# A change to a kernel

A Trainium2 kernel in raw Bass. Each change is traced through the code before it is run; then its result is given, and at the end why.

## The inputs

From the reference program:

~~~python
D_MODEL = 1024
BATCH = 1
SEQ = 1024
DEPTH = 2
N_MIXERS = 2
N_MLA = (DEPTH + 1) // 2
N_LRU = DEPTH // 2
MLA_HEADS = 8
QK_NOPE_DIM = 128
QK_ROPE_DIM = 64
V_HEAD_DIM = 128
Q_LORA_RANK = 384
KV_LORA_RANK = 256
ROPE_THETA = 10000.0
Q_BLOCK = 128
ATTN_SCALE = 1.0 / math.sqrt(QK_NOPE_DIM + QK_ROPE_DIM)
LRU_WIDTH = D_MODEL
LRU_BLOCKS = 8
LRU_BLOCK_SIZE = LRU_WIDTH // LRU_BLOCKS
CONV_WIDTH = 4
LRU_C = 8.0
FFN_HIDDEN = 4 * D_MODEL
NORM_EPS = 1e-6
kernel_name = "hybrid_mla_rglru_sandwich_trunk"
_drawn_inputs = setup_inputs
def setup_inputs(seed: int = 0) -> dict:
    key = jax.random.key(seed)
    ks = jax.random.split(key, 24)
    f32 = jnp.float32
    def nrm(k, shape, fan_in):
        return jax.random.normal(k, shape, f32) * (fan_in ** -0.5)
    def gain(k, shape):
        return 1.0 + 0.05 * jax.random.normal(k, shape, f32)
    x = jax.random.normal(ks[0], (BATCH, SEQ, D_MODEL), f32)
    positions = jnp.broadcast_to(jnp.arange(SEQ, dtype=jnp.int32), (BATCH, SEQ))
    mla_in = Q_LORA_RANK + KV_LORA_RANK + QK_ROPE_DIM
    u = jax.random.uniform(ks[14], (N_LRU, LRU_WIDTH), f32, 0.9, 0.999)
    s0 = u ** (1.0 / LRU_C)
    lam = jnp.log(s0) - jnp.log1p(-s0)
    return {
        "x": x,
        "positions": positions,
        "mix_pre_norm": gain(ks[1], (DEPTH, D_MODEL)),
        "mix_post_norm": gain(ks[2], (DEPTH, D_MODEL)),
        "ffn_pre_norm": gain(ks[3], (DEPTH, D_MODEL)),
        "ffn_post_norm": gain(ks[4], (DEPTH, D_MODEL)),
        "mla_w_in": nrm(ks[5], (N_MLA, D_MODEL, mla_in), D_MODEL),
        "mla_q_norm": gain(ks[6], (N_MLA, Q_LORA_RANK)),
        "mla_kv_norm": gain(ks[7], (N_MLA, KV_LORA_RANK)),
        "mla_w_uq": nrm(ks[8], (N_MLA, Q_LORA_RANK, MLA_HEADS * (QK_NOPE_DIM + QK_ROPE_DIM)), Q_LORA_RANK),
        "mla_w_ukv": nrm(ks[9], (N_MLA, KV_LORA_RANK, MLA_HEADS * (QK_NOPE_DIM + V_HEAD_DIM)), KV_LORA_RANK),
        "mla_w_o": nrm(ks[10], (N_MLA, MLA_HEADS * V_HEAD_DIM, D_MODEL), MLA_HEADS * V_HEAD_DIM),
        "lru_w_in": nrm(ks[11], (N_LRU, D_MODEL, 2 * LRU_WIDTH), D_MODEL),
        "lru_conv_w": nrm(ks[12], (N_LRU, CONV_WIDTH, LRU_WIDTH), CONV_WIDTH),
        "lru_conv_b": 0.01 * jax.random.normal(ks[13], (N_LRU, LRU_WIDTH), f32),
        "lru_w_a": nrm(ks[15], (N_LRU, LRU_BLOCKS, LRU_BLOCK_SIZE, LRU_BLOCK_SIZE), LRU_BLOCK_SIZE),
        "lru_b_a": 0.01 * jax.random.normal(ks[16], (N_LRU, LRU_WIDTH), f32),
        "lru_w_x": nrm(ks[17], (N_LRU, LRU_BLOCKS, LRU_BLOCK_SIZE, LRU_BLOCK_SIZE), LRU_BLOCK_SIZE),
        "lru_b_x": 0.01 * jax.random.normal(ks[18], (N_LRU, LRU_WIDTH), f32),
        "lru_lambda": lam,
        "lru_w_out": nrm(ks[19], (N_LRU, LRU_WIDTH, D_MODEL), LRU_WIDTH),
        "ffn_w_up": nrm(ks[20], (DEPTH, D_MODEL, FFN_HIDDEN), D_MODEL),
        "ffn_w_down": nrm(ks[21], (DEPTH, FFN_HIDDEN, D_MODEL), FFN_HIDDEN),
    }
def setup_inputs(seed=0):
    import zlib
    import numpy as np
    out = dict(_drawn_inputs(seed))
    spreads = {}
    factors = {'lru_conv_b': 4.212, 'lru_b_a': 63.146, 'lru_b_x': 24.706}
    for name, (base, spread) in spreads.items():
        noise = np.random.default_rng([zlib.crc32(name.encode()), seed]).standard_normal(out[name].shape)
        drawn = base * np.exp(spread * noise) if base else spread * noise
        out[name] = __import__('jax').numpy.asarray(drawn.astype(out[name].dtype))
    for name, factor in factors.items():
        out[name] = (out[name] * factor).astype(out[name].dtype)
    return out
~~~

## The kernel

This version passes the check below. Parts that the changes do not touch are left out, as marked.

~~~python
from collections import namedtuple
from contextlib import ExitStack
import numpy as np
import concourse.bass as bass
from concourse import mybir
F32 = mybir.dt.float32
F32R = mybir.dt.float32r
BF16 = mybir.dt.bfloat16
I32 = mybir.dt.int32
ACT = mybir.ActivationFunctionType
ALU = mybir.AluOpType
AX = mybir.AxisListType
P = 128
D = 1024
SEQ = 1024
TB = SEQ // P
KT = D // P
HALF = 512
# ... lines 19 to 21 left out
QRANK, KVRANK = 384, 256
QK, KK = QRANK // P, KVRANK // P
# ... lines 24 to 26 left out
GH = 4
# ... lines 28 to 31 left out
FFN = 4 * D
FG = 4
MLP_GROUPS = FFN // P // FG
CONV = 4
CH = D // P
LRU_C = 8.0
VEC_IN = CONV + 4
VEC = VEC_IN + 2
KB = 1024
AT_HT = 7 * KB
AT_S = AT_HT + 64 * KB
AT_RAW = AT_S + 32 * KB
AT_W = AT_RAW + 16 * KB
def inverse_frequencies():
    return (ROPE_THETA ** (-np.arange(0, ROPE, 2) / ROPE)).astype(np.float32)
def trunk(nc, x, positions, inv_freq, gains, qkv_gain, w_in_q, w_in_kv, w_heads, w_rope, w_o,
# ... lines 48 to 51 left out
    with ExitStack() as ctx:
        def sems(stage, *names):
            return namedtuple(stage, names)(*(ctx.enter_context(nc.semaphore(f"{stage}_{n}")) for n in names))
        xs = [nc.dram_tensor(f"x_after_{n}", (TB, P, D), F32, kind="Internal").ap() for n in range(3)]
        ps = ctx.enter_context(nc.psum_tensor("ps", [P, 8, HALF], F32))
# ... lines 57 to 69 left out
        hth = at("hth", [KT, SEQ], F32R, AT_HT)
        htl = at("htl", [KT, SEQ], F32R, AT_HT + 32 * KB)
        raw = at("raw", [4, D], F32, AT_RAW)
        rows = at("rows", [TB, D], F32, AT_S)
        gain0 = at("gain0", [D], F32, AT_W + 82 * KB)
        GAIN = 2
        xt = at("xt", [2, D], F32, AT_W + 80 * KB)
        def f32(ap):
            return ap.bitcast(F32)
        def three_passes(pe, dst, wh, wl, xh, xl, first, last):
            pe.matmul(dst, wh, xh, start=first, stop=False)
            pe.matmul(dst, wh, xl, start=False, stop=False)
            return pe.matmul(dst, wl, xh, start=False, stop=last)
        E = sems("end", "x_in0", "x_in1", "gain_in", "y_ready", "ss_y", "var_y", "rstd_y", "scaled", "x_new", "ss_x", "var_x",
                 "rstd_x", "hn", "turned", "ht_hi", "ht_lo", "x_out0", "x_out1")
        X_IN = sems("input", *(f"block{tb}" for tb in range(TB)))
        def pre(n, k):
            return TB * n + k
        def post(n, k):
            return TB * (n - 1) + k
# ... lines 90 to 101 left out
        def end_loads(sp, n):
            if n == 0:
                sp.dma_start(rows[:, 0, :], x_src[0][0]).then_inc(x_loaded(0, 0)[0], 16)
                sp.dma_start(gain0[:], gains[0:1, :].partition_broadcast(P)).then_inc(E.gain_in, 16)
                for tb in range(1, TB):
                    if tb <= 3:
                        mla_in_loads(sp, [tb - 1])
                    sp.dma_start(rows[:, tb, :], x_src[0][tb]).then_inc(x_loaded(0, tb)[0], 16)
                    if tb == 3:
                        mla_in_small(sp)
                        mla_in_loads(sp, [3])
                return
# ... lines 114 to 119 stand in the diff
            for tb in range(TB):
                sp.wait_ge(E.x_new, post(n, tb + 1))
                sp.dma_start(x_dst[n][tb], xt[:, tb % 2, :]).then_inc(x_stored(n, tb)[0], 16)
                if tb + 2 < TB:
                    sp.wait_ge(*x_stored(n, tb))
                    if n < 4:
                        sp.wait_ge(E.hn, pre(n, tb + 1))
                    sp.dma_start(xt[:, tb % 2, :], x_src[n][tb + 2]).then_inc(x_loaded(n, tb + 2)[0], 16)
# ... lines 128 to 132 left out
        def turned_banks(n, tb):
            bank = tb % 2 * 2 + (0 if n > 0 and tb >= TB - 2 else 4)
            return psf[:, bank * HALF:bank * HALF + D]
        def end_scalar(act, n, step, copies):
            if step < TB and n > 0:
                if copies:
                    act.wait_ge(copies, step + 1)
                    act.activation(rows[:, step, :], psf[:, step % 2 * D:step % 2 * D + D], ACT.Copy).then_inc(E.y_ready, 1)
                act.wait_ge(E.y_ready, post(n, step + 1))
                act.wait_ge(E.ss_x, pre(min(n, 3), max(0, step - 1)) if n < 4 else pre(3, TB))
                act.wait_ge(E.ss_y, post(n, step))
# ... lines 144 to 146 left out
            if 0 <= tb < TB and n < 4:
                if n > 0:
                    act.wait_ge(E.x_new, post(n, tb + 1))
# ... lines 150 to 154 left out
                if n > 0:
                    act.wait_ge(E.ss_y, post(n, min(step + 1, TB)))
# ... lines 157 to 159 left out
            if 0 <= tb < TB and n < 4:
                act.wait_ge(E.turned, pre(n, tb + 1))
                src = turned_banks(n, tb).rearrange("p (f t) -> p f t", f=KT)
                act.activation(hth[:, :, tb * P:(tb + 1) * P], src, ACT.Copy).then_inc(E.ht_hi, 1)
        def end_gpsimd(pool, n, step):
            if step < TB and n > 0:
                col = slice(step, step + 1)
                pool.wait_ge(E.ss_y, post(n, step + 1))
                pool.tensor_scalar(stat[:, 1, n, col], stat[:, 0, n, col], 1.0 / D, NORM_EPS, ALU.mult, ALU.add).then_inc(E.var_y, 1)
                pool.wait_ge(E.var_y, post(n, step + 1))
                pool.tensor_tensor(stat[:, 2, n, col], stat[:, 1, n, col], power[:], ALU.pow).then_inc(E.rstd_y, 1)
            tb = step - 1
            if 0 <= tb < TB:
                col = slice(tb, tb + 1)
                if n < 4:
                    pool.wait_ge(E.ss_x, pre(n, tb + 1))
                    pool.tensor_scalar(stat[:, 4, n, col], stat[:, 3, n, col], 1.0 / D, NORM_EPS, ALU.mult, ALU.add).then_inc(E.var_x, 1)
# ... lines 177 to 179 left out
            if n > 0 and tb < DVE_SUMS:
                pool.wait_ge(*x_loaded(n, tb))
                pool.wait_ge(E.scaled, post(n, tb + 1))
                pool.tensor_tensor(xt[:, tb % 2, :], xt[:, tb % 2, :], rows[:, tb, :], ALU.add).then_inc(E.x_new, 1)
        def end_vector(dve, n, step):
            tb = step
            if tb < TB and n > 0:
                if tb == 0:
                    dve.wait_ge(E.gain_in, gains_loaded(n))
                dve.wait_ge(E.rstd_y, post(n, tb + 1))
                dve.scalar_tensor_tensor(out=rows[:, tb, :], in0=rows[:, tb, :], scalar=stat[:, 2, n, tb:tb + 1],
                                         in1=raw[:, GAIN, :], op0=ALU.mult, op1=ALU.mult).then_inc(E.scaled, 1)
                if tb >= DVE_SUMS:
                    dve.wait_ge(*x_loaded(n, tb))
                    dve.wait_ge(E.scaled, post(n, tb + 1))
                    dve.wait_ge(E.x_new, post(n, tb))
                    dve.tensor_tensor(xt[:, tb % 2, :], xt[:, tb % 2, :], rows[:, tb, :], ALU.add).then_inc(E.x_new, 1)
            tb = step - 1
            if 0 <= tb < TB and n < 4:
# ... lines 199 to 202 left out
                else:
                    dve.wait_ge(E.x_new, post(n, tb + 1))
                dve.wait_ge(E.rstd_x, pre(n, tb + 1))
                dve.scalar_tensor_tensor(out=rows[:, tb, :], in0=x_block(n, tb), scalar=stat[:, 5, n, tb:tb + 1],
                                         in1=gain0[:] if n == 0 else raw[:, GAIN + 1, :], op0=ALU.mult, op1=ALU.mult).then_inc(E.hn, 1)
            tb = step - 2
            if 0 <= tb < TB and n < 4:
                dve.wait_ge(E.ht_hi, pre(n, tb + 1))
                src = turned_banks(n, tb).rearrange("p (f t) -> p f t", f=KT)
                dst = slice(tb * P, (tb + 1) * P)
                dve.tensor_tensor(htl[:, :, dst], src, f32(hth[:, :, dst]), ALU.subtract).then_inc(E.ht_lo, 1)
        def end_tensor(pe, n, tb):
# ... lines 215 to 217 left out
            if n > 0 and tb >= TB - 2:
                pe.wait_ge(E.y_ready, post(n, tb + 1))
            elif tb >= 2:
                pe.wait_ge(E.ht_lo, pre(n, tb - 1))
            dst = turned_banks(n, tb)
            for f in range(KT):
                mm = pe.transpose(dst[:, f * P:(f + 1) * P], rows[:, tb, f * P:(f + 1) * P], ident[:])
            mm.then_inc(E.turned, 1)
# ... lines 226 to 233 left out
        aT = at("aT", [KT * SEQ], F32, AT_S)
        wo_h = [at(f"wo_h{k}", [D], F32R, AT_W + 8 * KB * k) for k in range(KT)]
        wo_l = [at(f"wo_l{k}", [D], F32R, AT_W + 8 * KB * k + 4 * KB) for k in range(KT)]
        PROJ = {n: sems(f"proj{n}", "raw_in0", "raw_in1", "raw_in2", "raw_in3", "w_hi", "w_lo", "a_hi", "a_lo", "y_done")
                for n in (1, 3)}
        def proj_loads(sp, n, w, chunks):
            q = PROJ[n]
            for k in chunks:
                if k >= 4:
                    sp.wait_ge(q.w_lo, k - 3)
                sp.dma_start(raw[:, k % 4, :], w[k]).then_inc((q.raw_in0, q.raw_in1, q.raw_in2, q.raw_in3)[k % 4], 16)
        def proj_scalar(act, n, w_free, w_free_count, a_done, a_count):
            q = PROJ[n]
            act.wait_ge(w_free, w_free_count)
            for k in range(KT):
                act.wait_ge((q.raw_in0, q.raw_in1, q.raw_in2, q.raw_in3)[k % 4], 16 * (k // 4 + 1))
# ... lines 250 to 282 stand in the diff
        dn_h = at("dn_h", [FG, D], F32R, AT_W + 32 * KB)
        dn_l = at("dn_l", [FG, D], F32R, AT_W + 48 * KB)
        up_h = [at(f"up_h{s}", [KT, P], F32R, AT_W + (72 - 8 * s) * KB) for s in range(2)]
        up_l = [at(f"up_l{s}", [KT, P], F32R, AT_W + (76 - 8 * s) * KB) for s in range(2)]
        relu = at("relu", [2, HALF], F32, AT_W + 80 * KB)
        squared = at("squared", [2, HALF], F32, AT_W + 84 * KB)
        MLP = {n: sems(f"mlp{n}", "raw_in0", "raw_in1", "raw_in2", "raw_in3", "w_hi", "w_lo", "up_done", "relu", "sq",
                       "u_hi", "u_lo", "down_done", "y_sum") for n in (2, 4)}
        SLOT = {("up", 0): 0, ("up", 1): 1, ("down", 0): 2, ("down", 1): 3,
                ("up", 2): 0, ("down", 2): 1, ("up", 3): 2, ("down", 3): 3}
        def mlp_loads_first(sp, n, layer, kinds):
            q = MLP[n]
            if "up" in kinds:
                sp.dma_start(raw[:, 0, :], w_up[layer, 0]).then_inc(q.raw_in0, 16)
                sp.dma_start(raw[:, 1, :], w_up[layer, 1]).then_inc(q.raw_in1, 16)
            if "down" in kinds:
                sp.dma_start(raw[:, 2, :], w_down[layer, 0]).then_inc(q.raw_in2, 16)
                sp.dma_start(raw[:, 3, :], w_down[layer, 1]).then_inc(q.raw_in3, 16)
        SPLITS = [("down", 0), ("down", 1), ("up", 2), ("down", 2), ("up", 3), ("down", 3), ("up", 4), ("up", 5)]
        UP_ORDER = [(0, 0), (1, 0), (0, 1), (1, 1), (2, 0), (2, 1), (3, 0), (3, 1)]
        def mlp_sync(sp, n, layer):
            q = MLP[n]
            ins = (q.raw_in0, q.raw_in1, q.raw_in2, q.raw_in3)
            def load(src, row, slot, split_before):
                sp.wait_ge(q.w_lo, split_before)
                sp.dma_start(raw[:, slot, :], src[layer, row]).then_inc(ins[slot], 16)
            def group(g, last):
                rows_ = [sp.snap(g * FG + i) for i in range(2, FG + 2)] if not isinstance(g, int) else [g * FG + i for i in range(2, FG + 2)]
# ... lines 311 to 314 left out
                if not last:
# ... lines 316 to 319 left out
            with sp.Fori(0, MLP_GROUPS - 1) as g:
                group(g, False)
            group(MLP_GROUPS - 1, True)
        def mlp_chunk(n, g, kind, i):
            slot = SLOT[kind, i % FG]
            early = (kind, i) in (("down", 0), ("down", 1))
            arrived = 32 * g + (16 if early else 32 if i < FG else 48)
# ... lines 327 to 331 left out
        def split_hi(act, q, chunk):
            slot, arrived, hi, lo = chunk
            act.wait_ge((q.raw_in0, q.raw_in1, q.raw_in2, q.raw_in3)[slot], arrived)
            act.activation(hi, raw[:, slot, 0:hi.shape[1]], ACT.Copy).then_inc(q.w_hi, 1)
        def split_lo(dve, q, chunk, count):
            slot, arrived, hi, lo = chunk
            dve.wait_ge(q.w_hi, count)
            dve.tensor_tensor(lo, raw[:, slot, 0:hi.shape[1]], f32(hi), ALU.subtract).then_inc(q.w_lo, 1)
        def mlp_scalar(act, n):
            q = MLP[n]
            def evacuate(g, *numbers):
                for i in numbers:
# ... lines 344 to 347 left out
                    act.activation(relu[:, i % 2, :], ps[:, 4 + i % 4, :], ACT.Relu).then_inc(q.relu, 1)
                    act.wait_ge(q.relu, 8 * g + i + 1)
                    act.activation(u_h[:, ft, half * HALF:(half + 1) * HALF], relu[:, i % 2, :], ACT.Square).then_inc(q.u_hi, 1)
# ... lines 351 to 371 left out
        def mlp_vector(dve, n, early):
            q = MLP[n]
            def evacuate(g, *numbers):
                for i in numbers:
                    ft, half = UP_ORDER[i]
                    cut = slice(half * HALF, (half + 1) * HALF)
                    dve.wait_ge(q.sq, 8 * g + i + 1)
                    dve.wait_ge(q.u_hi, 8 * g + i + 1)
                    dve.tensor_tensor(u_l[:, ft, cut], squared[:, i % 2, :], f32(u_h[:, ft, cut]), ALU.subtract).then_inc(q.u_lo, 1)
# ... lines 381 to 405 left out
            dve.wait_ge(q.y_sum, 1 + TB * (MLP_GROUPS - 1))
# ... lines 407 to 412 left out
        def mlp_gpsimd(pool, n):
# ... lines 414 to 416 left out
            def group(g):
                for i in range(2 * FG):
                    pool.wait_ge(q.relu, 8 * g + i + 1)
                    if i >= 2:
                        pool.wait_ge(q.u_lo, 8 * g + i - 1)
# ... lines 422 to 425 left out
        def mlp_up(pe, n, g, i):
# ... lines 427 to 432 left out
            pe.wait_ge(q.w_lo, 8 * g + (1, 2, 5, 7)[ft])
            if i >= 4:
                pe.wait_ge(q.relu, 8 * g + i - 3)
            for k in range(KT):
                mm = three_passes(pe, ps[:, 4 + i % 4, :], up_h[ft % 2][:, k, :], up_l[ft % 2][:, k, :],
# ... lines 438 to 441 left out
        def mlp_tensor(pe, n, fills):
            q = MLP[n]
            def down(g, tb, bank_free):
                blk = slice(tb * P, (tb + 1) * P)
# ... lines 446 to 448 left out
                for ft in range(FG):
                    if tb == 0:
                        pe.wait_ge(q.u_lo, 8 * g + UP_ORDER.index((ft, 1)) + 1)
                    for c in range(D // HALF):
                        cut = slice(c * HALF, (c + 1) * HALF)
                        mm = three_passes(pe, ps[:, tb % 2 * 2 + c, :], u_h[:, ft, blk], u_l[:, ft, blk],
# ... lines 455 to 480 left out
        KVW = KVRANK + ROPE
# ... lines 482 to 504 left out
        IN_CHUNKS = [(w_in_q, wq_h, wq_l, 0), (w_in_q, wq_h, wq_l, 1), (w_in_q, wq_h, wq_l, 2),
                     (w_in_kv, wkv_h, wkv_l, 0), (w_in_kv, wkv_h, wkv_l, 1), (w_in_kv, wkv_h, wkv_l, 2)]
        def flat(t):
            return t[:].rearrange("p a b -> p (a b)")
        def in_cut(c):
            w, hi, lo, i = IN_CHUNKS[c]
            return slice(i * D, min((i + 1) * D, w.shape[1]))
        def mla_in_loads(sp, chunks):
            for c in chunks:
                w, cut = IN_CHUNKS[c][0], in_cut(c)
# ... lines 515 to 522 left out
        def mla_in_split_hi(act, chunks):
            for c in chunks:
                w, hi, lo, i = IN_CHUNKS[c]
                cut = in_cut(c)
                act.wait_ge((A.raw_in0, A.raw_in1, A.raw_in2, A.raw_in3)[c % 4], 16 * (c // 4 + 1))
                act.activation(flat(hi)[:, cut], raw[:, c % 4, 0:cut.stop - cut.start], ACT.Copy).then_inc(A.w_hi, 1)
        def mla_in_split_lo(dve, chunks):
            for c in chunks:
                w, hi, lo, i = IN_CHUNKS[c]
                cut = in_cut(c)
# ... lines 533 to 538 left out
        def mla_in_scalar(act):
            for step in range(LATENT_LAG + 2 * TB + 1):
# ... lines 541 to 555 left out
                if i >= 1:
# ... lines 557 to 560 left out
                    src = ps[:, 2 + (i - 1) % 2, 0:tiles * P].rearrange("p (f t) -> p f t", f=tiles)
# ... lines 562 to 613 left out
        def mla_in_vector(dve):
            for step in range(LATENT_LAG + 2 * TB + 1):
# ... lines 616 to 633 left out
                if i >= 1:
                    tb, (rank, _, tiles, hi, lo) = (i - 1) % TB, latent_of(i - 1)
                    dst = slice(tb * P, (tb + 1) * P)
                    dve.wait_ge(A.hi, i)
                    src = ps[:, 2 + (i - 1) % 2, 0:tiles * P].rearrange("p (f t) -> p f t", f=tiles)
# ... lines 639 to 659 left out
            for c in range(2):
                cut = slice(c * HALF, (c + 1) * HALF)
                dve.wait_ge(A.k_hi, c + 1)
                dve.tensor_tensor(krot_l[:, cut], ps[:, 4 + c, :], f32(krot_h[:, cut]), ALU.subtract).then_inc(A.k_lo, 1)
        def mla_in_tensor(pe):
# ... lines 665 to 672 left out
            for step in range(LATENT_LAG + 2 * TB):
# ... lines 674 to 682 left out
                else:
                    width, wh, wl = KVW, wkv_h, wkv_l
# ... lines 685 to 690 left out
                for k in range(KT):
                    if i == 0:
                        pe.wait_ge(A.w_lo, ((k + 1) * QRANK - 1) // D + 1)
                    mm = three_passes(pe, ps[:, i % 2, 0:width], hth[:, k, blk], htl[:, k, blk], wh[:, k, :], wl[:, k, :],
# ... lines 695 to 700 left out
            for c in range(2):
                for t in range(4):
                    tb = 4 * c + t
                    mm = pe.transpose(ps[:, 4 + c, t * P:(t + 1) * P], kturn[:, tb].rearrange("p a b -> p (a b)"), ident[:])
# ... lines 705 to 798 left out
        def part_of(step, j, i):
            cut = slice(i * HALF, (i + 1) * HALF)
# ... lines 801 to 805 left out
        def mla_scalar(act):
# ... lines 807 to 811 left out
            def rope_copy(g, t):
                for n in (2 * t, 2 * t + 1):
                    act.wait_ge(B.rope_turned, TB * g + n + 1)
                    src = ps[:, 4 + n % 2, :].rearrange("p (h t) -> p h t", h=GH)
# ... lines 816 to 861 left out
        def mla_vector(dve):
            def rotate(g, t):
                dve.wait_ge(B.rope_done, 4 * g + t + 1)
                src = ps[:, 2 * (t % 2), :].rearrange("p (b h r) -> p b h r", b=2, h=GH)
# ... lines 866 to 887 left out
            def project(g, step, j, i):
                n = projections(step, j, i)
                hi, lo = part_of(step, j, i)
# ... lines 891 to 899 left out
            def normalise(g, j, i):
                n = TB * j + i
                col = slice(i, i + 1)
                row = probs_of(i, slice(0, (i + 1) * P))
# ... lines 904 to 912 left out
            def copy_out(g, j, half):
                dve.wait_ge(B.pv, TURNS * g + 12 * j + (4, 12)[half])
                dve.tensor_copy(aT[:, bass.ds(g * (GH * SEQ) + j * SEQ + half * HALF, HALF)], out_bank()).then_inc(B.out_copied, 1)
            with dve.Fori(0, GROUPS) as g:
                dve.wait_ge(B.rw_hi, g + 1)
                dve.tensor_tensor(flat(rw_l), raw[:, 2, 0:ROPEW], f32(flat(rw_h)), ALU.subtract).then_inc(B.rw_lo, 1)
# ... lines 919 to 937 left out
        def mla_tensor(pe):
            def rope_product(g, t):
                if t >= 2:
                    pe.wait_ge(B.rope_read, 4 * g + t - 1)
                for b in range(2):
                    blk = slice((2 * t + b) * P, (2 * t + b + 1) * P)
                    for k in range(QK):
                        mm = three_passes(pe, ps[:, 2 * (t % 2), b * 256:(b + 1) * 256], cq_h[:, k, blk], cq_l[:, k, blk],
                                          rw_h[:, k, :], rw_l[:, k, :], k == 0, k == QK - 1)
                mm.then_inc(B.rope_done, 1)
            def rope_turn(g, t):
                pe.wait_ge(B.qsplit_lo, 4 * g + t + 1)
                for b in range(2):
# ... lines 951 to 953 left out
                    for h in range(GH):
                        mm = pe.transpose(ps[:, 4 + n % 2, h * P:(h + 1) * P], qsplit[t % 2][:, b, h].rearrange("p a b -> p (a b)"), ident[:])
                    mm.then_inc(B.rope_turned, 1)
            def project(g, step, j, i):
                n = projections(step, j, i)
                dst = proj_bank(n - 1)
# ... lines 960 to 964 left out
                cut = slice(i * HALF, (i + 1) * HALF)
                if step == "q":
                    for k in range(QK):
                        w = slice(k * P, (k + 1) * P)
                        mm = three_passes(pe, dst, hh[:, w], hl[:, w], cq_h[:, k, cut], cq_l[:, k, cut], k == 0, k == QK - 1)
                elif step == "k":
                    for k in range(KK):
                        w = slice((QK + k) * P, (QK + k + 1) * P)
                        mm = three_passes(pe, dst, hh[:, w], hl[:, w], ckv_h[:, k, cut], ckv_l[:, k, cut], k == 0, k == KK - 1)
                else:
                    for t in range(4):
                        blk = slice((4 * i + t) * P, (4 * i + t + 1) * P)
                        for k in range(KK):
                            w = slice((QK + KK + k) * P, (QK + KK + k + 1) * P)
                            mm = three_passes(pe, dst[:, t * P:(t + 1) * P], ckv_h[:, k, blk], ckv_l[:, k, blk],
                                              hh[:, w], hl[:, w], k == 0, k == KK - 1)
                mm.then_inc(B.projected, 1)
            def scores(g, j, i):
                qh, ql, kh, kl = qn_h[j % 2], qn_l[j % 2], kn_h[j % 2], kn_l[j % 2]
                n = TB * j + i
                blk = slice(i * P, (i + 1) * P)
                if i % 4 == 0:
                    pe.wait_ge(B.part_lo, NPROJ * g + max(projections(which, j, i // 4) for which in "qk"))
# ... lines 988 to 991 left out
                for c in range(i // 4 + 1):
                    width = min(HALF, (i + 1) * P - c * HALF)
                    dst = ps[:, i % 2 * 2 + c, 0:width]
# ... lines 995 to 998 left out
                mm = pe.matmul(ps[:, i % 2 * 2 + c, width - P:width], identr[:], maskr[:], start=False, stop=True)
                mm.then_inc(B.scores, 1)
            def turn(g, j, m):
# ... lines 1002 to 1009 left out
                for q in range(q0 // P, 4):
                    mm = pe.transpose(ps[:, 4 + n % 2, q * P:(q + 1) * P], probs_of(4 * half + q, slice(kb * P, (kb + 1) * P)), ident[:])
                mm.then_inc(B.turned, 1)
            def pv(g, j, m):
# ... lines 1014 to 1022 left out
                mm = three_passes(pe, out_bank()[:, q0:HALF], v_h[:, kb, :], v_l[:, kb, :], pt_h[:, n % 2, q0:HALF],
                                  pt_l[:, n % 2, q0:HALF], kb == 0, m in (3, 11))
                mm.then_inc(B.pv, 1)
            pe.wait_ge(A.lo, 2 * TB)
            pe.wait_ge(A.k_lo, 2)
            with pe.Fori(0, GROUPS) as g:
                pe.wait_ge(B.rw_lo, g + 1)
                for step in TENSOR_STEPS:
# ... lines 1031 to 1033 left out
                    elif kind == "rope_turn":
                        rope_turn(g, *of)
                    elif kind in "qkv":
                        project(g, *step)
                    elif kind == "scores":
                        scores(g, *of)
                    elif kind == "turn":
                        turn(g, *of)
                    elif kind == "pv":
                        pv(g, *of)
                pe.wait_ge(B.out_copied, OUTS * g + OUTS)
        rec_h = at("rec_h", [KT, P], F32R, AT_W + 72 * KB)
        rec_l = at("rec_l", [KT, P], F32R, AT_W + 76 * KB)
        gw_h = at("gw_h", [KT, P], F32R, AT_W + 64 * KB)
        gw_l = at("gw_l", [KT, P], F32R, AT_W + 68 * KB)
        ax_h = at("ax_h", [2, P], F32R, AT_W + 8 * KB)
        ax_l = at("ax_l", [2, P], F32R, AT_W + 9 * KB)
        xc_h = at("xc_h", [SEQ], F32R, AT_W + 10 * KB)
        xc_l = at("xc_l", [SEQ], F32R, AT_W + 14 * KB)
        PAD = CONV - 1
        rec = at("rec", [SEQ + 8], F32, AT_W + 18 * KB)
        o = AT_W + 23 * KB
        xc = at("xc", [SEQ], F32, o)
        gate = at("gate", [SEQ], F32, o + 4 * KB)
        rgate = at("rgate", [SEQ], F32, o + 8 * KB)
        igate = at("igate", [SEQ], F32, o + 12 * KB)
        tanh = at("tanh", [SEQ], F32, o + 16 * KB)
        root = at("root", [SEQ], F32, o + 20 * KB)
        winv = at("winv", [SEQ], F32, o + 24 * KB)
        wtmp = at("wtmp", [SEQ], F32, o + 28 * KB)
        agate = at("agate", [SEQ], F32, o + 32 * KB)
        bgate = at("bgate", [SEQ], F32, o + 36 * KB)
        vec = at("vec", [CH, VEC], F32, 6304)
# ... lines 1067 to 1073 stand in the diff
            if "rec" in kinds:
                sp.dma_start(raw[:, 0, :], w_rec[0]).then_inc(L.raw_in0, 16)
            if "gate" in kinds:
                sp.dma_start(raw[:, 1, :], w_gate[0]).then_inc(L.raw_in1, 16)
            if "ax" in kinds:
                sp.dma_start(raw[:, 2, 0:2 * P], w_ax[0]).then_inc(L.raw_in2, 16)
        def lru_sync(sp):
            with sp.Fori(0, CH - 1) as n:
                row = sp.snap(n + 1)
                sp.wait_ge(L.w_lo, 3 * n + 1)
                sp.dma_start(raw[:, 0, :], w_rec[row]).then_inc(L.raw_in0, 16)
                sp.wait_ge(L.w_lo, 3 * n + 2)
                sp.dma_start(raw[:, 1, :], w_gate[row]).then_inc(L.raw_in1, 16)
                sp.wait_ge(L.w_lo, 3 * n + 3)
                sp.dma_start(raw[:, 2, 0:2 * P], w_ax[row]).then_inc(L.raw_in2, 16)
        LRU_WEIGHTS = {"rec": (0, rec_h, rec_l), "gate": (1, gw_h, gw_l), "ax": (2, ax_h, ax_l)}
        def lru_split_hi(act, n, which):
# ... lines 1091 to 1100 stand in the diff
        def tile_vec(k):
            return tilev[:, k:k + 1]
        def lru_scalar(act):
            act.wait_ge(L.vec_in, 16)
            act.activation(dtmp[:, 0, :], vec[:, :, V_LAM], ACT.Abs).then_inc(L.setup, 1)
            act.wait_ge(L.setup, 1)
            act.activation(dtmp[:, 1, :], dtmp[:, 0, :], ACT.Exp, scale=-1.0).then_inc(L.setup, 1)
            lru_split_hi(act, 0, "ax")
            def tile(n, last):
                act.wait_ge(L.rec_done, n + 1)
                act.activation(rec[:, PAD:PAD + SEQ], pair(BANKS_REC), ACT.Copy).then_inc(L.rec_copied, 1)
                if not last:
                    lru_split_hi(act, n + 1, "rec")
# ... lines 1114 to 1119 stand in the diff
                act.wait_ge(L.ax_done, n + 1)
                act.activation(rgate[:], pair(BANKS_R), ACT.Sigmoid, bias=tile_vec(V_B_A)).then_inc(L.sigmoid, 1)
                act.activation(igate[:], pair(BANKS_I), ACT.Sigmoid, bias=tile_vec(V_B_X)).then_inc(L.sigmoid, 1)
                act.wait_ge(L.sigmoid, 2 * n + 1)
                act.activation(tanh[:], rgate[:], ACT.Tanh, scale=tile_vec(V_DECAY)).then_inc(L.tanh, 1)
                act.activation(winv[:], rgate[:], ACT.Exp, scale=tile_vec(V_DECAY2)).then_inc(L.estimate, 1)
                act.wait_ge(L.tanh, n + 1)
                act.activation(root[:], tanh[:], ACT.Sqrt, scale=4.0).then_inc(L.root, 1)
                if not last:
                    lru_split_hi(act, n + 1, "ax")
            with act.Fori(0, CH - 1) as n:
                tile(n, False)
            tile(CH - 1, True)
        def lru_setup_vector(dve):
            chain = 2
            def after(ins):
                nonlocal chain
                ins.then_inc(L.setup, 1)
                chain += 1
                dve.wait_ge(L.setup, chain)
            e, s, s2, p = dtmp[:, 1, :], dtmp[:, 2, :], dtmp[:, 3, :], dtmp[:, 4, :]
            dve.wait_ge(L.setup, 2)
# ... lines 1142 to 1146 left out
            for k in range(15, 1, -2):
                after(dve.scalar_tensor_tensor(out=p, in0=p, scalar=1.0 / k, in1=s2, op0=ALU.add, op1=ALU.mult))
            after(dve.scalar_tensor_tensor(out=p, in0=p, scalar=1.0, in1=s, op0=ALU.add, op1=ALU.mult))
            after(dve.tensor_scalar(s, vec[:, :, V_LAM], -1.0, 0.0, ALU.mult, ALU.max))
            after(dve.scalar_tensor_tensor(out=p, in0=p, scalar=2.0, in1=s, op0=ALU.mult, op1=ALU.add))
            after(dve.tensor_scalar(vec[:, :, V_DECAY], p, LRU_C / 2, None, ALU.mult))
            after(dve.tensor_scalar(vec[:, :, V_DECAY2], p, -LRU_C, None, ALU.mult))
        vec_flat = vec[:].rearrange("p a b -> p (a b)")
# ... lines 1155 to 1163 stand in the diff
                for k in range(CONV - 1):
# ... lines 1165 to 1176 stand in the diff
                dve.wait_ge(L.tanh, n + 1)
                dve.scalar_tensor_tensor(out=wtmp[:], in0=tanh[:], scalar=1.0, in1=winv[:], op0=ALU.add, op1=ALU.mult).then_inc(L.inv, 1)
                dve.wait_ge(L.inv, 3 * n + 2)
                dve.scalar_tensor_tensor(out=winv[:], in0=wtmp[:], scalar=2.0, in1=winv[:], op0=ALU.subtract, op1=ALU.mult).then_inc(L.inv, 1)
# ... lines 1181 to 1191 stand in the diff
                dve.wait_ge(L.scan, n + 1)
# ... lines 1193 to 1212 stand in the diff
            pe.wait_ge(L.w_lo, 3 * n + slot + 1)
            for half in halves:
                cut = slice(half * HALF, (half + 1) * HALF)
                for k in range(KT):
                    mm = three_passes(pe, ps[:, banks + half, :], wh[:, k, :], wl[:, k, :], hth[:, k, cut], htl[:, k, cut],
                                      k == 0, k == KT - 1)
            if 1 in halves:
                mm.then_inc(done, 1)
        def lru_first(pe, which):
            pe.wait_ge(E.ht_lo, pre(2, TB - 2))
            lru_project(pe, 0, which, (0,))
        def lru_tensor(pe):
            def gates(n):
                pe.wait_ge(L.w_lo, 3 * n + 3)
                pe.wait_ge(L.xc_lo, n + 1)
                for g, banks in ((0, BANKS_R), (1, BANKS_I)):
                    for half in range(2):
                        cut = slice(half * HALF, (half + 1) * HALF)
                        mm = three_passes(pe, ps[:, banks + half, :], ax_h[:, g, :], ax_l[:, g, :], xc_h[:, cut], xc_l[:, cut], True, True)
                mm.then_inc(L.ax_done, 1)
            pe.wait_ge(E.ht_lo, pre(2, TB))
            lru_project(pe, 0, "rec", (1,))
            lru_project(pe, 0, "gate", (1,))
            gates(0)
            with pe.Fori(1, CH) as n:
                lru_project(pe, n, "rec", (0, 1))
                lru_project(pe, n, "gate", (0, 1))
                gates(n)
        C = sems("const", "zeroed", "ident", "mask", "power", "rounded")
        block = ctx.enter_context(nc.Block())
        @block.sync
        def _(sp):
            end_loads(sp, 0)
            mla_in_loads(sp, range(4, 6))
            sp.dma_start(vec[:, :, 0:VEC_IN], lru_vec).then_inc(L.vec_in, 16)
            mla_loads(sp)
            sp.wait_ge(B.hw_lo, HEADS)
            sp.wait_ge(B.pv, TURNS * GROUPS)
            proj_loads(sp, 1, w_o, range(2))
# ... lines 1252 to 1265 stand in the diff
            sp.wait_ge(L.w_lo, 3 * CH)
            proj_loads(sp, 3, w_out, range(4))
# ... lines 1268 to 1280 stand in the diff
            mla_in_scalar(act)
            act.wait_ge(C.mask, 1)
            act.activation(identr[:], ident[:], ACT.Copy).then_inc(C.rounded, 1)
            act.activation(maskr[:], mask[:], ACT.Copy).then_inc(C.rounded, 1)
            mla_scalar(act)
            proj_scalar(act, 1, B.pv, TURNS * GROUPS, B.out_copied, OUTS * GROUPS)
            for step in range(STEPS):
                end_scalar(act, 1, step, PROJ[1].y_done)
                if step in EARLY:
                    split_hi(act, MLP[2], mlp_first_up(2, EARLY.index(step)))
            mlp_scalar(act, 2)
            for step in range(STEPS):
                end_scalar(act, 2, step, None)
# ... lines 1294 to 1300 stand in the diff
                    split_hi(act, MLP[4], mlp_first_up(4, EARLY.index(step)))
            mlp_scalar(act, 4)
            for step in range(STEPS):
                end_scalar(act, 4, step, None)
        @block.vector
        def _(dve):
            mla_in_vector(dve)
            mla_vector(dve)
            proj_vector(dve, 1)
            for step in range(STEPS):
                end_vector(dve, 1, step)
                if step in EARLY:
                    split_lo(dve, MLP[2], mlp_first_up(2, EARLY.index(step)), EARLY.index(step) + 1)
            mlp_vector(dve, 2, lambda i: lru_split_lo(dve, 0, ("rec", "gate")[i]))
            lru_vector(dve)
            proj_vector(dve, 3)
            for step in range(STEPS):
                end_vector(dve, 3, step)
                if step in EARLY:
                    split_lo(dve, MLP[4], mlp_first_up(4, EARLY.index(step)), EARLY.index(step) + 1)
# ... lines 1321 to 1351 left out
            mlp_tensor(pe, 2, [lambda: lru_first(pe, "rec"), lambda: lru_first(pe, "gate")])
# ... lines 1353 to 1355 left out
def packed(inputs):
# ... lines 1357 to 1368 left out
    ax = np.stack([f("lru_w_a")[0], f("lru_w_x")[0]], axis=2).reshape(CH, P, 2 * P)
# ... lines 1370 to 1402 left out
~~~

## The check

Each version is built for the chip and then run in the instruction-level simulator with its race detector on. The run must end, and the outputs must be finite and agree with the reference within bounds. A version can fail by a data race, a semaphore race, a deadlock, NaN or inf, wrong values, a read of memory that it has not written, or a refusal by the build. The simulator fills memory that was never written with NaN and refuses most reads of bytes that still belong to an earlier tile. The race detector takes semaphore waits and drains, with what follows from them, as order. Queue order serves between TensorE's matmuls and transposes, except in the row-tile case below; on another engine it does not order a compute instruction's write after an earlier compute instruction's read, whatever the distance. It also counts as data races, when nothing orders them, two engines on one PSUM bank and 32-partition quadrant, reads included; two matmuls from different row tiles of one tiling mode into one bank and quadrant; and two Pool instructions in which different Q7 cores both read or both write the same 16 partitions, the cores being counted from each operand's start partition. A wait on an engine's compute instruction covers its earlier compute instructions. Most reads of SBUF or PSUM bytes last written under another tensor's name are refused, padding included.

## Change 1, to the kernel above

~~~diff
--- before.py
+++ after.py
@@ -114,6 +114,7 @@
             sp.dma_start(raw[:, GAIN, :], gains[2 * n - 1:2 * n, :].partition_broadcast(P)).then_inc(E.gain_in, 16)
             if n < 4:
                 sp.dma_start(raw[:, GAIN + 1, :], gains[2 * n:2 * n + 1, :].partition_broadcast(P)).then_inc(E.gain_in, 16)
+        def end_x_loads(sp, n):
             sp.dma_start(xt[:, 0, :], x_src[n][0]).then_inc(E.x_in0, 16)
             sp.dma_start(xt[:, 1, :], x_src[n][1]).then_inc(E.x_in1, 16)
         def end_sync(sp, n):
@@ -250,33 +251,44 @@
                 act.activation(wo_h[k][:], raw[:, k % 4, :], ACT.Copy).then_inc(q.w_hi, 1)
                 if k == 0:
                     act.wait_ge(a_done, a_count)
-                act.activation(hth[:, k, :], aT[:, k * SEQ:(k + 1) * SEQ], ACT.Copy).then_inc(q.a_hi, 1)
-            act.wait_ge(q.a_lo, KT)
+                act.activation(hth[:, k, 0:HALF], aT[:, k * SEQ:k * SEQ + HALF], ACT.Copy).then_inc(q.a_hi, 1)
+            for k in range(KT):
+                act.activation(hth[:, k, HALF:SEQ], aT[:, k * SEQ + HALF:(k + 1) * SEQ], ACT.Copy).then_inc(q.a_hi, 1)
+            act.wait_ge(q.a_lo, 2 * KT)
         def proj_vector(dve, n):
             q = PROJ[n]
             for k in range(KT):
                 dve.wait_ge(q.w_hi, k + 1)
                 dve.tensor_tensor(wo_l[k][:], raw[:, k % 4, :], f32(wo_h[k][:]), ALU.subtract).then_inc(q.w_lo, 1)
                 dve.wait_ge(q.a_hi, k + 1)
-                dve.tensor_tensor(htl[:, k, :], aT[:, k * SEQ:(k + 1) * SEQ], f32(hth[:, k, :]), ALU.subtract).then_inc(q.a_lo, 1)
+                dve.tensor_tensor(htl[:, k, 0:HALF], aT[:, k * SEQ:k * SEQ + HALF], f32(hth[:, k, 0:HALF]), ALU.subtract).then_inc(q.a_lo, 1)
+            for k in range(KT):
+                dve.wait_ge(q.a_hi, KT + k + 1)
+                dve.tensor_tensor(htl[:, k, HALF:SEQ], aT[:, k * SEQ + HALF:(k + 1) * SEQ], f32(hth[:, k, HALF:SEQ]),
+                                  ALU.subtract).then_inc(q.a_lo, 1)
         def proj_tensor(pe, n, fills):
             q = PROJ[n]
+            def product(tb, k):
+                blk = slice(tb * P, (tb + 1) * P)
+                for c in range(D // HALF):
+                    cut = slice(c * HALF, (c + 1) * HALF)
+                    mm = three_passes(pe, ps[:, tb % 2 * 2 + c, :], hth[:, k, blk], htl[:, k, blk], wo_h[k][:, cut], wo_l[k][:, cut],
+                                      k == 0, k == KT - 1)
+                if k == KT - 1:
+                    mm.then_inc(q.y_done, 1)
             for step in range(STEPS):
-                if step < TB:
-                    tb = step
-                    if tb >= 2:
-                        pe.wait_ge(E.y_ready, post(n, tb - 1))
+                if step == 0:
                     for k in range(KT):
-                        if tb == 0:
-                            pe.wait_ge(q.w_lo, k + 1)
-                            pe.wait_ge(q.a_lo, k + 1)
-                        blk = slice(tb * P, (tb + 1) * P)
-                        for c in range(D // HALF):
-                            dst = ps[:, tb % 2 * 2 + c, :]
-                            cut = slice(c * HALF, (c + 1) * HALF)
-                            mm = three_passes(pe, dst, hth[:, k, blk], htl[:, k, blk], wo_h[k][:, cut], wo_l[k][:, cut],
-                                              k == 0, k == KT - 1)
-                    mm.then_inc(q.y_done, 1)
+                        pe.wait_ge(q.w_lo, k + 1)
+                        pe.wait_ge(q.a_lo, k + 1)
+                        product(0, k)
+                        product(1, k)
+                elif 2 <= step < TB:
+                    pe.wait_ge(E.y_ready, post(n, step - 1))
+                    for k in range(KT):
+                        if step == TB // 2:
+                            pe.wait_ge(q.a_lo, KT + k + 1)
+                        product(step, k)
                 end_tensor_step(pe, n, step, fills)
         u_h = at("u_h", [FG, SEQ], F32R, AT_W)
         u_l = at("u_l", [FG, SEQ], F32R, AT_W + 16 * KB)
@@ -1067,7 +1079,7 @@
         tilev = at("tilev", [VEC], F32, 6624)
         dtmp = at("dtmp", [5, CH], F32, 6688)
         V_CONV_B, V_B_A, V_B_X, V_LAM, V_DECAY, V_DECAY2 = range(CONV, VEC)
-        L = sems("lru", "vec_in", "raw_in0", "raw_in1", "raw_in2", "w_hi", "w_lo", "setup", "padded", "tile_vec", "rec_done", "gate_done",
+        L = sems("lru", "vec_in", "raw_in0", "raw_in1", "raw_in2", "w_hi", "w_lo", "setup", "tile_vec", "rec_done", "gate_done",
                  "ax_done", "rec_copied", "gated", "conv", "xc_hi", "xc_lo", "sigmoid", "tanh", "estimate", "root", "inv", "decay", "u",
                  "ix", "b", "scan", "out")
         def lru_loads_first(sp, kinds):
@@ -1091,10 +1103,10 @@
             slot, hi, lo = LRU_WEIGHTS[which]
             act.wait_ge((L.raw_in0, L.raw_in1, L.raw_in2)[slot], 16 * n + 16)
             act.activation(flat(hi), raw[:, slot, 0:flat(hi).shape[1]], ACT.Copy).then_inc(L.w_hi, 1)
-        def lru_split_lo(dve, n, which):
+        def lru_split_lo(engine, n, which):
             slot, hi, lo = LRU_WEIGHTS[which]
-            dve.wait_ge(L.w_hi, 3 * n + slot + 1)
-            dve.tensor_tensor(flat(lo), raw[:, slot, 0:flat(hi).shape[1]], f32(flat(hi)), ALU.subtract).then_inc(L.w_lo, 1)
+            engine.wait_ge(L.w_hi, 3 * n + slot + 1)
+            engine.tensor_tensor(flat(lo), raw[:, slot, 0:flat(hi).shape[1]], f32(flat(hi)), ALU.subtract).then_inc(L.w_lo, 1)
         BANKS_REC, BANKS_GATE, BANKS_R, BANKS_I = 4, 6, 0, 2
         def pair(b):
             return psf[:, b * HALF:b * HALF + D]
@@ -1114,6 +1126,7 @@
                 act.wait_ge(L.conv, CONV * n + CONV)
                 act.activation(xc_h[:], xc[:], ACT.Copy).then_inc(L.xc_hi, 1)
                 act.wait_ge(L.gate_done, n + 1)
+                act.wait_ge(L.out, n + 1)
                 act.activation(gate[:], pair(BANKS_GATE), ACT.Gelu_apprx_tanh).then_inc(L.gated, 1)
                 if not last:
                     lru_split_hi(act, n + 1, "gate")
@@ -1155,9 +1168,10 @@
         def lru_vector(dve):
             lru_setup_vector(dve)
             lru_split_lo(dve, 0, "ax")
-            dve.wait_ge(L.padded, 1)
-            def tile(n, last):
-                dve.tensor_copy(tilev[:], vec_flat[:, bass.ds(n * VEC, VEC)] if not last else vec_flat[:, n * VEC:(n + 1) * VEC]).then_inc(L.tile_vec, 1)
+            dve.wait_ge(L.out, 1)
+            def convolve(n):
+                cols = slice(n * VEC, (n + 1) * VEC) if isinstance(n, int) else bass.ds(n * VEC, VEC)
+                dve.tensor_copy(tilev[:], vec_flat[:, cols]).then_inc(L.tile_vec, 1)
                 dve.wait_ge(L.tile_vec, n + 1)
                 dve.wait_ge(L.rec_copied, n + 1)
                 dve.tensor_scalar(xc[:], rec[:, PAD:PAD + SEQ], tile_vec(CONV - 1), tile_vec(V_CONV_B), ALU.mult, ALU.add).then_inc(L.conv, 1)
@@ -1165,12 +1179,10 @@
                     dve.wait_ge(L.conv, CONV * n + k + 1)
                     dve.scalar_tensor_tensor(out=xc[:], in0=rec[:, k:k + SEQ], scalar=tile_vec(k), in1=xc[:], op0=ALU.mult,
                                              op1=ALU.add).then_inc(L.conv, 1)
-                if not last:
-                    lru_split_lo(dve, n + 1, "rec")
+            def convolved_lo(n):
                 dve.wait_ge(L.xc_hi, n + 1)
                 dve.tensor_tensor(xc_l[:], xc[:], f32(xc_h[:]), ALU.subtract).then_inc(L.xc_lo, 1)
-                if not last:
-                    lru_split_lo(dve, n + 1, "gate")
+            def recur(n, last):
                 dve.wait_ge(L.estimate, n + 1)
                 dve.tensor_scalar(winv[:], winv[:], 0.5, 0.5, ALU.mult, ALU.add).then_inc(L.inv, 1)
                 dve.wait_ge(L.inv, 3 * n + 1)
@@ -1181,11 +1193,14 @@
                 dve.wait_ge(L.inv, 3 * n + 3)
                 dve.wait_ge(L.root, n + 1)
                 dve.scalar_tensor_tensor(out=bgate[:], in0=root[:], scalar=-1.0, in1=winv[:], op0=ALU.mult, op1=ALU.mult).then_inc(L.u, 1)
+                if not last:
+                    dve.wait_ge(L.ix, n + 1)
+                    convolve(n + 1)
                 dve.tensor_tensor(agate[:], tanh[:], winv[:], ALU.mult).then_inc(L.decay, 1)
+                if not last:
+                    convolved_lo(n + 1)
                 dve.wait_ge(L.decay, 2 * n + 1)
                 dve.tensor_scalar(agate[:], agate[:], 2.0, 1.0, ALU.mult, ALU.add).then_inc(L.decay, 1)
-                if not last:
-                    lru_split_lo(dve, n + 1, "ax")
                 dve.wait_ge(L.decay, 2 * n + 2)
                 dve.wait_ge(L.b, n + 1)
                 dve.tensor_tensor_scan(rgate[:], agate[:], bgate[:], 0.0, ALU.mult, ALU.add).then_inc(L.scan, 1)
@@ -1193,20 +1208,28 @@
                 dve.wait_ge(L.gated, n + 1)
                 dst = aT[:, n * SEQ:(n + 1) * SEQ] if last else aT[:, bass.ds(n * SEQ, SEQ)]
                 dve.tensor_tensor(dst, gate[:], rgate[:], ALU.mult).then_inc(L.out, 1)
+            convolve(0)
+            convolved_lo(0)
             with dve.Fori(0, CH - 1) as n:
-                tile(n, False)
-            tile(CH - 1, True)
+                recur(n, False)
+            recur(CH - 1, True)
         def lru_gpsimd(pool):
             pool.wait_ge(MLP[2].down_done, TB * MLP_GROUPS)
-            pool.memset(rec[:, 0:PAD], 0.0).then_inc(L.padded, 1)
-            def tile(n):
+            pool.memset(rec[:, 0:PAD], 0.0).then_inc(L.out, 1)
+            def tile(n, last):
+                if not last:
+                    lru_split_lo(pool, n + 1, "rec")
+                    lru_split_lo(pool, n + 1, "gate")
                 pool.wait_ge(L.sigmoid, 2 * n + 2)
                 pool.tensor_tensor(igate[:], igate[:], xc[:], ALU.mult).then_inc(L.ix, 1)
                 pool.wait_ge(L.u, n + 1)
                 pool.wait_ge(L.ix, n + 1)
                 pool.tensor_tensor(bgate[:], bgate[:], igate[:], ALU.mult).then_inc(L.b, 1)
-            with pool.Fori(0, CH) as n:
-                tile(n)
+                if not last:
+                    lru_split_lo(pool, n + 1, "ax")
+            with pool.Fori(0, CH - 1) as n:
+                tile(n, False)
+            tile(CH - 1, True)
         def lru_project(pe, n, which, halves):
             slot, wh, wl = LRU_WEIGHTS[which]
             banks, done = ((BANKS_REC, L.rec_done), (BANKS_GATE, L.gate_done))[slot]
@@ -1252,14 +1275,16 @@
             proj_loads(sp, 1, w_o, range(2, KT))
             sp.wait_ge(PROJ[1].w_lo, KT)
             end_loads(sp, 1)
+            end_x_loads(sp, 1)
             mlp_loads_first(sp, 2, 0, ("up",))
             end_sync(sp, 1)
             mlp_loads_first(sp, 2, 0, ("down",))
             mlp_sync(sp, 2, 0)
             sp.wait_ge(MLP[2].w_lo, 8 * MLP_GROUPS)
-            sp.wait_ge(MLP[2].u_lo, 8 * MLP_GROUPS)
             end_loads(sp, 2)
             lru_loads_first(sp, ("rec", "gate"))
+            sp.wait_ge(MLP[2].u_lo, 8 * MLP_GROUPS)
+            end_x_loads(sp, 2)
             end_sync(sp, 2)
             lru_loads_first(sp, ("ax",))
             lru_sync(sp)
@@ -1268,13 +1293,15 @@
             proj_loads(sp, 3, w_out, range(4, KT))
             sp.wait_ge(PROJ[3].w_lo, KT)
             end_loads(sp, 3)
+            end_x_loads(sp, 3)
             mlp_loads_first(sp, 4, 1, ("up",))
             end_sync(sp, 3)
             mlp_loads_first(sp, 4, 1, ("down",))
             mlp_sync(sp, 4, 1)
             sp.wait_ge(MLP[4].w_lo, 8 * MLP_GROUPS)
+            end_loads(sp, 4)
             sp.wait_ge(MLP[4].u_lo, 8 * MLP_GROUPS)
-            end_loads(sp, 4)
+            end_x_loads(sp, 4)
             end_sync(sp, 4)
         @block.scalar
         def _(act):
@@ -1294,7 +1321,7 @@
                 if step in EARLY:
                     lru_split_hi(act, 0, ("rec", "gate")[EARLY.index(step)])
             lru_scalar(act)
-            proj_scalar(act, 3, L.out, CH, L.out, CH)
+            proj_scalar(act, 3, L.out, CH + 1, L.out, CH + 1)
             for step in range(STEPS):
                 end_scalar(act, 3, step, PROJ[3].y_done)
                 if step in EARLY:
~~~

### Trace

**Step 1. The hunks in order.**
- `end_loads` is split. The gain loads (raw slots 2 and 3) stay, and the `xt` loads move to `end_x_loads`.
- `proj_scalar` and `proj_vector`: `hth`/`htl` are now split in two column halves, and `a_hi`/`a_lo` count to 2·KT = 16.
- `proj_tensor`: blocks 0 and 1 are interleaved over k in banks 0,1 and 2,3.
- `L.padded` is removed.
- `lru_split_lo` takes any engine.
- `lru_scalar`: `act.wait_ge(L.out, n + 1)` is added before the write of `gate`.
- `lru_vector`: `convolve`, `convolved_lo` and `recur` replace `tile`. Block n+1 is convolved inside `recur(n)`.
- `lru_gpsimd`: the pad memset increments `L.out`. Pool does the low splits rec, gate and ax for n+1, incrementing `L.w_lo`.
- sync: the `u_lo` wait moves after the gain loads for n = 2 and 4.
- `proj_scalar(act, 3, ...)` waits for CH + 1 = 9.

**Step 2. Gain loads ahead of `u_lo`.** Do raw slots 2,3 still have readers? `sp.wait_ge(MLP[2].w_lo, 8 * MLP_GROUPS)` = 64 precedes them, and w_lo is the last reader of each raw chunk. `xt` at AT_W+80 KB shares bytes with `relu` and `squared`. Its loads still follow the `u_lo` wait, which covers the readers of `squared`. The LRU loads go to raw 0 and 1, also behind w_lo.

**Step 3. Projection splits.** For k = 0 the first halves bring a_hi to 1, and for k = 7 to 8. The second halves run 9 to 16. DVE waits `k + 1`, then `KT + k + 1`, in the order of ACT's increments. The tensor side waits a_lo k+1 for blocks 0 and 1 (columns 0..255, in the first half). At step 4 it waits 9..16, where columns 512 onward begin. Steps 2 and 3 read columns up to 511, which are covered. `rows` shares AT_S with `aT`, and ACT writes `rows` only after `act.wait_ge(q.a_lo, 2 * KT)`, when all reads of `aT` are done.

**Step 4. Projection banks.** Step 0 writes banks 0..3. Step 2 waits y_ready post(n,1), so block 0's banks have been copied out. Step 3 waits for block 1. Accumulation of block 0 (banks 0,1) and block 1 (banks 2,3) is open together but in different banks, so no start flag clears the other's bits. Increments of y_done come at k = 7, block 0 before block 1, and TensorE matmuls complete in order.

**Step 5. `L.out` with two incrementing engines.** Can the memset's increment be mistaken for an output? Pool brings it to 1. DVE executes `dve.wait_ge(L.out, 1)` before any of its own increments, so the values are ordered: memset 1, out(0) 2, out(7) 9. ACT's wait at n = 0 needs 1. At n = 3 it needs 4, meaning out(2) has finished reading `gate`. The last wait of 9 is out(7).

**Step 6. Buffers under the moved convolution.** `convolve(n+1)` overwrites `xc` and `tilev`. Pool's read of `xc` is covered by `dve.wait_ge(L.ix, n + 1)`. The `xc_l` subtraction reached PE through xc_lo, then ax_done, sigmoid and ix, so it is covered too. The `tilev` reads by ACT's tanh and exp of tile n precede `L.estimate` n+1, awaited at the top of `recur`. `xc_l` is rewritten after gates(n), again through ix. ACT rewrites `rgate`, `tanh`, `root`, `winv` and `igate` for n+1 only after L.out reaches n+2, that is after out(n), which follows the decay reads, the scan and b(n).

**Step 7. Can the new order deadlock?** In `recur(0)` DVE waits rec_copied 2. ACT finishes tile 0 with the ax split, whose load needs w_lo 3, then needs rec_done 2. PE needs w_lo 4, from Pool at the start of its tile 0. Pool needs w_hi 4 and 5. ACT's gate split (5) comes after L.out 1, which is the memset. Then `convolved_lo(1)` needs xc_hi 2, which ACT reaches before its L.out 2 wait. At n = 6 the same holds for block 7, and n = 7 has no convolution. No cycle appears.

**Step 8. `L.w_lo` with two incrementing engines.** The first three increments are DVE's: rec(0) and gate(0) inside `mlp_vector`, then ax(0) after `lru_setup_vector`. The fourth is Pool's: `lru_split_lo(pool, n + 1, "rec")`, gated only by `engine.wait_ge(L.w_hi, 3 * n + slot + 1)`, which is 4 for block 1. What must happen before w_hi = 4? ACT does ax(0) high (3), waits rec_done 1, copies `rec`, and splits rec(1) high (4). rec_done 1 needs PE's rec product, which waits w_lo 1. The raw_in0 value 32 needs SP's load of row 1, behind `sp.wait_ge(L.w_lo, 3 * n + 1)` = 1. None of these needs DVE's ax(0) low split.

DVE reaches ax(0) only after a serial chain of small setup instructions. ACT contributes L.setup 1 and 2 to it and does not await its end before w_hi 4. Pool itself waits for `down_done`, performs the memset and then waits for w_hi, with no wait on DVE's ax(0).

**Step 9. What the unordered increment meets.** With rec(0) and gate(0) done, w_lo is 2. Pool's rec(1) low split can make it 3 while DVE's ax(0) is pending. SP's third wait in its first trip, `sp.wait_ge(L.w_lo, 3 * n + 3)` = 3, can then be met by the wrong increment. It launches `raw[:, 2, 0:2 * P]` from `w_ax[1]` while DVE still has to read raw slot 2 for ax(0). PE's `pe.wait_ge(L.w_lo, 3 * n + 3)` at n = 0 has the same ambiguity. Its data is saved by `L.xc_lo`, which DVE raises later in its program. SP has no such second wait. Before the change all these increments came from DVE in order.

**Step 10. Does timing or a later line order it?** The PE half product of rec(0), 24 matmuls, probably takes longer than some of the setup chain, so the intended increment may well come first in a run. That is no semaphore order. `E.x_new`, by contrast, has `dve.wait_ge(E.x_new, post(n, tb))` between Pool's and DVE's increments, and here there is no counterpart. From block 1 onward only Pool increments w_lo, in rec, gate, ax order.

**Step 11. Pool operands.** `raw`, `rec_l`, `gw_l` and `ax_l` are all SBUF, so the rule that GpSimd cannot touch PSUM is kept. Each high split of n+1 follows rec_done, gate_done or ax_done of n, so PE has finished with the low weights.

**Step 12. Weighing.** The projection, padding and convolution changes close. The handover of `L.w_lo` from DVE to Pool does not: Pool's fourth increment is unordered with DVE's third, and waits for 3 can be met by either. The forecast is a semaphore race, with a data race on raw slot 2 as its consequence. The remaining doubt is whether the actual timing hides it from the detector.

Verdict before the run: it fails with a semaphore race (chance of passing: 12 in 100).

### Result

The version failed with a semaphore race.

~~~text
SemaphoreRace: Pool (I-4116) increments semaphore 227:lru_w_lo from 3 to 4 and is not ordered after SP (I-9403)'s wait for it >= 3, which can be met by DVE (I-3367) (incremented it to 3) and also by this update: on hardware the wait may pass after either.
~~~

## Trying a fix

Steps 8 and 9 found this: Pool's I-4116 is the rec(1) split raising lru_w_lo from 3 to 4, DVE's I-3367 is the ax(0) split, and SP's I-9403 awaits 3. Pool needs one wait for 3 before its first split; its later increments then follow.

~~~diff
--- before.py
+++ after.py
@@ -1217,4 +1217,5 @@
             pool.wait_ge(MLP[2].down_done, TB * MLP_GROUPS)
             pool.memset(rec[:, 0:PAD], 0.0).then_inc(L.out, 1)
+            pool.wait_ge(L.w_lo, 3)
             def tile(n, last):
                 if not last:
~~~

The first three increments are all DVE's, so Pool's fourth now follows every increment that the waits for 3 of SP and PE count. The new risk is a deadlock, but DVE reaches the ax(0) split without needing more than setup and w_hi 3, and the memset that it awaits afterwards stands before the new wait. A second fault in the moved convolution or the projection halves could still show, though their recounted chains close. Chance of passing: 88 in 100.

The patched version passed the check.

The pass confirms that `pool.wait_ge(L.w_lo, 3)` orders Pool's first increment after DVE's third and brings no deadlock. It did not test the moved splits one by one, and the patched version was not run on a chip. The patch cures the fault. It gives up only the overlap of Pool's rec split for tile 1 with DVE's pending ax split for tile 0. A separate semaphore for Pool's increments, with the waits of SP, PE and Pool's successors divided between the two, could keep that overlap.

## Why change 1 failed

The rule behind the message, for `wait_ge` and increments of 1 as on `L.w_lo` here: an increment that a wait did not count must be ordered after the wait, or after the increments that the wait counted. Before the change one engine, DVE, made all these increments in program order, so each later one followed those counted.

A chip could be harmed (not run): the Trainium skill's architecture page says engines run in parallel and synchronize only through semaphores. With Pool early, SP could load `w_ax[1]` over `raw[:, 2, 0:2 * P]` before DVE subtracts `w_ax[0]`, spoiling `ax_l`.

The trace in hindsight. Steps 8 and 9 decided it, and both hold. The first result settles the doubt in step 12: DVE made the third increment first, and the detector still objected. The consequence on raw slot 2 was not shown by that run. Step 8 places tile 0's first two splits inside `mlp_vector`, whose body is partly left out, though the printed lambda passed to it supports this. The pass of the patched version bears out that the other hunks brought no fault that the check finds.

To carry over. When part of a counted sequence moves to a second engine but keeps its semaphore, start at the new engine's first increment. For each wait on the semaphore, check that every increment which the wait does not count is ordered after that wait, or else after the increments which it counts.
